# A change to a kernel

A Trainium2 kernel in raw Bass. Each change is traced through the code before it is run; then its result is given, and at the end why.

## The inputs

From the reference program:

~~~python
D_MODEL = 1024
BATCH = 1
SEQ = 512
DEPTH = 2
D_NSA = 512
D_LRU = 512
D_CONV = 512
D_MIX = D_NSA + D_LRU + D_CONV
HEAD_DIM = 64
N_HEADS = D_NSA // HEAD_DIM
N_KV = 2
N_REP = N_HEADS // N_KV
KV_W = N_KV * HEAD_DIM
L_CMP = 32
S_CMP = 16
CMP_HIDDEN = 256
L_SLC = 64
K_SEL = 16
WINDOW = 512
Q_BLOCK = 128
N_BRANCH = 3
ROPE_THETA = 10000.0
LRU_BLOCKS = 8
LRU_BLOCK_W = D_LRU // LRU_BLOCKS
LRU_CONV = 4
LRU_C = 8.0
CONV_K = 31
EPS = 1e-6
NEG = -1e30
FORCE = 1e4
COL_SIZES = (D_NSA, KV_W, KV_W, KV_W, KV_W, KV_W, KV_W, N_HEADS * N_BRANCH,
             D_NSA, D_LRU, D_LRU, D_CONV, D_CONV, D_CONV)
N_IN = D_NSA * 2 + KV_W * 6 + N_HEADS * N_BRANCH + D_LRU * 2 + D_CONV * 3
GRID_W = 64
MEM_LEN = 256
NEG_2 = -1e30
A_HEADS = 8
A_KV_HEADS = 2
B_HEADS = 8
B_KV_HEADS = 2
B_WINDOW = 128
C_HEADS = 8
C_Q_RANK = 256
C_KV_RANK = 128
C_NOPE = 64
C_ROPE = 32
C_V = 64
D_HEADS = 8
D_WIN_R = 8
D_WIN_C = 16
X_HEADS = 4
X_HEAD_DIM = 128
IN_AB = sum(AB_SIZES)
def setup_inputs(seed=0):
    out = dict(first_inputs(seed))
    for name, value in second_inputs(seed + 1).items():
        if name != "x":
            out[name + "_2"] = value
    return out
def setup_inputs(seed=0):
    import zlib
    import numpy as np
    out = dict(_drawn_inputs(seed))
    spreads = {}
    factors = {'norm_g': 3.485,
     'b_gate': 8.0,
     'cmp_pos': 8.0,
     'lru_b_a': 8.0,
     'lru_b_i': 8.0,
     'conv_dw_b': 3.587,
     'conv_ln_g': 6.511,
     'conv_ln_b': 7.163,
     'g_mix_2': 3.475,
     'g_qa_2': 8.0,
     'g_ka_2': 8.0,
     'sink_b_2': 64.0,
     'g_cq_2': 8.0,
     'g_ckv_2': 8.0,
     'rpb_d_2': 6.407,
     'g_xq_2': 7.287,
     'g_mem_2': 4.42}
    for name, (base, spread) in spreads.items():
        noise = np.random.default_rng([zlib.crc32(name.encode()), seed]).standard_normal(out[name].shape)
        drawn = base * np.exp(spread * noise) if base else spread * noise
        out[name] = __import__('jax').numpy.asarray(drawn.astype(out[name].dtype))
    for name, factor in factors.items():
        out[name] = (out[name] * factor).astype(out[name].dtype)
    return out
~~~

## The kernel

This version passes the check below. Parts that the changes do not touch are left out, as marked.

~~~python
from contextlib import ExitStack
import numpy as np
import concourse.bass as bass
from concourse import mybir
F32 = mybir.dt.float32
F32R = mybir.dt.float32r
I32 = mybir.dt.int32
ALU = mybir.AluOpType
ACT = mybir.ActivationFunctionType
AX = mybir.AxisListType
P = 128
T = 512
NT = T // P
D = 1024
DC = D // P
LAYERS = 2
HD = 64
# ... lines 18 to 21 left out
CONV_K = 31
# ... lines 23 to 32 left out
RAW_RING = 7
SPLIT_RING = 4
# ... lines 35 to 49 stand in the diff
HEAD_KINDS = ("q", "z_nsa", "qn", "qr")
class Strip:
    def __init__(self, part, kind, idx, weight, layer, col, chunks, operand, width=P, cols=T, twice=False, stat=None):
        self.part, self.kind, self.idx, self.weight, self.layer = part, kind, idx, weight, layer
        self.col, self.width, self.chunks, self.operand, self.cols = col, width, chunks, operand, cols
# ... lines 55 to 57 left out
        if kind in HEAD_KINDS:
            first = col - P * idx + HD * idx
            self.columns = np.concatenate([np.arange(first, first + HD), np.arange(first + 4 * HD, first + 5 * HD)])
class Piece:
    def __init__(self, at, k, m, w, strip):
        self.at, self.k, self.m, self.w, self.strip = at, k, m, w, strip
        self.whole = strip.whole
        self.pool = not self.whole and not (strip.part[0] in ("XK", "XV") and k)
def plan():
    strips = []
    def add(*a, **k):
# ... lines 69 to 75 stand in the diff
             ("z_nsa", 0), ("z_nsa", 1), ("z_nsa", 2), ("z_nsa", 3)]
        for kind, *i in b:
            if kind == "c":
                add(("B", l), "cmp1", tuple(i), "cmp_w1", (l, i[0]), P * i[1], 16, ("cmp", l, i[0]), cols=2 * N_CMP)
            elif kind == "d":
# ... lines 81 to 86 stand in the diff
            add(("OUT", l), "resid", c, "w_out", l, P * c, 12, ("mix", l), stat=("h1", l + 1) if l + 1 < LAYERS else ("h2", 0))
    for l in range(LAYERS):
# ... lines 89 to 120 left out
        for half in range(2):
# ... lines 122 to 128 left out
    at, pieces = 0, []
    for n, s in enumerate(strips):
        s.n, s.pieces = n, []
# ... lines 132 to 138 left out
def part_range(strips, part):
    ns = [s.n for s in strips if s.part == part]
    return range(ns[0], ns[-1] + 1)
# ... lines 142 to 149 left out
PARAM_AT = {}
# ... lines 151 to 166 left out
def build(nc, stream, x_in, mem_in, pos_in, par_in, const_in, extra_in, lruw_in, bias_in, out, counts):
    STRIPS, PIECES, _ = plan()
    new = {}
    first_pass = counts is None
    with ExitStack() as ctx:
# ... lines 172 to 178 left out
        def mark(topic, key=None, by=1):
            seen = new.setdefault(topic, {})
            seen["#"] = seen.get("#", 0) + by
            assert key is None or key not in seen, (topic, key)
            if key is not None:
                seen[key] = seen["#"]
            return sem(topic), by
        def after(topic, key=None):
            if key is None:
                return sem(topic), new[topic]["#"]
            if first_pass:
                return sem(topic), 1
            return sem(topic), counts[topic][key]
# ... lines 192 to 206 left out
        ybuf = sb("ybuf", [P, 12, T])
# ... lines 208 to 213 left out
        PAD = CONV_K - 1
        CONV_W = 4 * (PAD + T)
# ... lines 216 to 222 stand in the diff
        bank = [ctx.enter_context(nc.psum_tensor(f"bank{i}", [P, T], F32)) for i in range(8)]
        def C(name):
            a, w = CONST_AT[name]
            return consts[:, a:a + w]
        def PR(name, l=0, i=0, w=1):
            a, _ = PARAM_AT[(name, l)]
            return par[:, a + i:a + i + w]
# ... lines 230 to 253 left out
        def tiles(part):
# ... lines 255 to 281 left out
            elif kind in ("A2", "B2", "C2", "D2"):
                half = part[1]
                heads = range(8) if kind in ("A2", "B2") else range(4)
                for j in range(len(heads) // 2):
                    for i in range(NT):
                        for r in range(2):
# ... lines 288 to 312 left out
                            out.append(dict(q=q, k=k, nk=nk, mask=mask, scale=scale, sink=sink, gate=None, pv=pv,
                                            size=2, pos=r, width=HD, y=ybuf[:, yc, qs], chunks=[yc]))
# ... lines 315 to 337 left out
        u_lru, xc, lr, li, la, gb = tmp(0, T + 3), temp[:, T + 8:2 * T + 8], temp[:, 2 * T + 8:3 * T + 8], \
# ... lines 339 to 342 left out
        vraw = [tmp(4), tmp(5)]
        cmpf = temp[:, 6 * T:6 * T + 1024]
        hid = temp[:, 8 * T:8 * T + 124].rearrange("p (c n) -> p c n", c=2)
        vcr = temp[:, 8 * T + 124:8 * T + 186]
        kcr = temp[:, 8 * T + 186:8 * T + 248]
# ... lines 348 to 353 stand in the diff
        upb, actf = tmp(2), tmp(3)
        mstd = tmp(5, MEM)
# ... lines 356 to 371 left out
        UNITS = []
# ... lines 373 to 424 left out
        for i, step in enumerate(PROGRAM):
            if step[0] == "attend":
                FOLLOWS[step[1]] = next(part_range(STRIPS, st[1])[0] for st in PROGRAM[i:] if st[0] == "strips")
        TURNS = [s.n for s in STRIPS if s.kind in ("v_s", "v_w", "v", "vd", "ukv", "xv")]
# ... lines 429 to 451 stand in the diff
                PROGRAM[i] = ("end", ENDS)
                ENDS += 1
        def split_topic(p):
            return "weights_split_pool" if PIECES[p].pool else "weights_split"
        SLOT_OF, BEFORE_IN_SLOT, used = {}, {}, [None] * SPLIT_RING
        for p, q in enumerate(PIECES):
            if not q.whole:
# ... lines 459 to 464 stand in the diff
            return temp[:, (6 * T + MEM * h):(6 * T + MEM * h + MEM)]
        def mixed(name, k):
            return ybuf[:, mixed_chunk(name, k), :]
        def mixed_chunk(name, k):
            if name[0] == "mix":
                return (4, 0, 8)[k // 4] + k % 4
            return (k + 4) % 8 if name == ("mix2", 1) else k
        def extras(part):
            ex = {}
            def at(i, *stage):
                ex.setdefault(i, []).append(stage)
# ... lines 476 to 493 stand in the diff
                for k in range(4):
                    at(4 + k, "split", ("mix2", 0), k)
                for j in range(3):
                    at(8 * (j + 1) + 8, "split", ("mix2", 0), 4 + j)
# ... lines 498 to 542 left out
        def sums(t):
            at = 136 + t["size"] * (t["g"] % (SUMS // t["size"]))
# ... lines 545 to 571 left out
        def _(sp):
            sp.dma_start(par[:, :], par_in).then_inc(*mark("par_in", 0, 16))
            def load(p):
                q = PIECES[p]
                at, m, w = q.at, q.m, q.w
                if p >= RAW_RING:
                    last = p - RAW_RING
# ... lines 579 to 588 left out
            sp.dma_start(ybuf[:, 1, :].bitcast(I32), pos_in.partition_broadcast(P)).then_inc(*mark("pos_in", 0, 16))
            for p in range(STRIPS[2].pieces[0], len(PIECES)):
                load(p)
            for c in range(DC):
                sp.wait_ge(*after("y_out", c))
                sp.dma_start(out[P * c:P * c + P, :], ybuf[:, c, :]).then_inc(*mark("stored", c, 16))
            sp.wait_ge(*after("stored"))
        @block.tensor
        def _(pe):
# ... lines 598 to 601 left out
            def factor_sum(name):
                _, total, nt, at, _, _, _ = sums_of(name)
                if name == ("h1", 0):
                    pe.wait_ge(*after("const_in", 0))
                pe.wait_ge(*after("squares_added", (name, DC - 1)))
# ... lines 607 to 611 left out
            def factor_spread(name):
# ... lines 613 to 617 left out
                if name == ("h2", 0):
                    r = sums_of(("first", 0))[5]
# ... lines 620 to 631 stand in the diff
                    else:
                        pe.wait_ge(*after(split_topic(p), p))
                    for k in range(k0, k0 + m):
                        if k in between:
                            between[k]()
                        if fresh and s.operand[0] == "cmp":
                            pe.wait_ge(*after("cmp_blocks", s.operand[1:]))
                        elif fresh and s.operand[0] == "hid":
                            pe.wait_ge(*after("cmp_silu", (s.operand[1:], k)))
                        elif fresh:
                            pe.wait_ge(*after("operand", (s.operand, k)))
                        cols = slice((k - k0) * w, (k - k0) * w + w)
                        if s.whole:
                            ins = pe.matmul(dst, w_raw[:, p % RAW_RING, cols], whole_operand(s.operand, k), start=(k == 0), stop=(k == s.chunks - 1))
                        else:
                            j = SLOT_OF[p]
                            ins = three(dst, (w_hi[:, j, cols], w_lo[:, j, cols]), operand(s.operand, k), k == 0, k == s.chunks - 1)
                    ins.then_inc(*mark("weights_used", p))
            def side(n):
# ... lines 651 to 655 left out
                if s.n in TURNS:
                    src, _ = turn_src(s)
                    pe.wait_ge(*after("strip_taken", n))
# ... lines 659 to 663 left out
                if s.kind == "cmp2" and s.idx == 1:
                    pe.wait_ge(*after("strip_taken", n))
# ... lines 666 to 722 left out
            def attend(part):
                ts, between = ATT[part], extras(part)
                def scores(pair):
                    for t in pair:
# ... lines 727 to 733 stand in the diff
                            if x == 1:
                                ins.then_inc(*mark("scores", t["a"]))
                def turn(t):
# ... lines 737 to 739 left out
                        pe.wait_ge(*after("probs_copied", a - 2))
                    for b, (_, rows) in enumerate(t["pv"]):
# ... lines 742 to 750 stand in the diff
                                    stop=(branch == branches - 1 and last))
                    if last:
                        ins.then_inc(*mark("values", a))
# ... lines 754 to 761 stand in the diff
                            for t in pair:
                                value(t, b)
# ... lines 764 to 768 left out
                for i in range(len(ts) + OUT_LAG + 1):
                    if i % 2 == 0:
# ... lines 771 to 773 left out
                        if TURN_LAG <= s < len(pairs) + TURN_LAG:
                            for t in pairs[s - TURN_LAG]:
# ... lines 776 to 781 stand in the diff
                if kind in ("ln_sum", "ln_var"):
                    pe.wait_ge(*after("ln_added" if kind == "ln_sum" else "ln_squares", l))
                    for i in range(NT):
                        ins = pe.matmul(bank[0][:, i:i + 1], u_conv[:, 0, PAD + P * i:PAD + P * i + P], C("ones")[:, 0:1], start=True, stop=True)
                    ins.then_inc(*mark(kind, l))
                elif kind in ("ln_spread", "ln_spread_factor"):
                    pe.wait_ge(*after("ln_mean" if kind == "ln_spread" else "ln_factor", l))
                    f = LN_MEAN if kind == "ln_spread" else LN_R
# ... lines 790 to 794 left out
            def pe_end(k):
                pe.drain().then_inc(*mark("part_ended_pe", ("P", k)))
                pe.wait_ge(*after("part_ended_act", ("A", k)))
                pe.wait_ge(*after("part_ended", ("D", k)))
            seen = set()
            for step in PROGRAM:
                kind = step[0]
                if kind == "strips":
                    rng = part_range(STRIPS, step[1])
                    name = FACTOR.get(step[1])
                    for n in rng:
                        between = {}
                        if name is not None and n == rng[0] + 1:
                            between = {0: lambda: factor_sum(name), 3 * STRIPS[n].chunks // 4: lambda: factor_spread(name)}
# ... lines 809 to 820 left out
        def _(act):
            state = {"split": 0}
            def split_to(p_end):
                while state["split"] <= min(p_end, len(PIECES) - 1):
                    p = state["split"]
                    state["split"] += 1
                    if PIECES[p].whole:
                        continue
                    m, w, j = PIECES[p].m, PIECES[p].w, SLOT_OF[p]
                    act.wait_ge(*after(f"weights_in{p % RAW_RING}", p))
                    if BEFORE_IN_SLOT[p] is not None:
                        act.wait_ge(*after("weights_used", BEFORE_IN_SLOT[p]))
                    act.activation(w_hi[:, j, 0:m * w], w_raw[:, p % RAW_RING, 0:m * w], ACT.Copy
                                   ).then_inc(*mark("weights_high", p))
# ... lines 835 to 841 left out
            def norm(name, g, l, last):
                if name in LAST_USE:
                    act.wait_ge(*after("weights_used", last_of(LAST_USE[name])))
                for c in range(DC):
# ... lines 846 to 851 left out
                    else:
                        act.wait_ge(*after("strip_taken", SOURCE[name][c]))
# ... lines 854 to 866 left out
                act.wait_ge(*after("factor_spread", name))
                act.activation(mstd if name[0] == "mem" else rstd[:, :], bank[7][:, 0:P * nt], ACT.Copy).then_inc(*mark("factor_in", name))
# ... lines 869 to 876 stand in the diff
                    act.wait_ge(*after("strip_taken", n))
                    act.activation(gb, gb, ACT.Sigmoid).then_inc(*mark("glu_sig", n))
                elif k == "g":
                    act.wait_ge(*after("strip_taken", n))
                    act.activation(gsb, gsb, ACT.Sigmoid, bias=PR("b_gate", s.layer)[0:24, :]).then_inc(*mark("gates_sig", s.layer))
                elif k in ("qn", "kn", "cq", "ckv"):
                    act.wait_ge(*after("strip_taken", n))
# ... lines 884 to 886 left out
                elif k == "cmp1":
                    kv, c = s.idx
                    act.wait_ge(*after("strip_taken", n))
                    act.activation(hid[:, c, :], hid[:, c, :], ACT.Silu).then_inc(*mark("cmp_silu", (s.layer, c)))
                elif k == "pw2":
                    act.wait_ge(*after("strip_taken", n))
                    high(("mix", s.layer), 8 + s.idx, mixed(("mix", s.layer), 8 + s.idx))
                elif k == "resid" and s.stat is not None:
                    act.wait_ge(*after("strip_taken", n))
                    if s.stat == ("h2", 0):
                        x = x_t[:, s.idx, :]
                        square(("first", 0), s.idx, x)
                        act.wait_ge(*after("squares", (("first", 0), s.idx)))
                        act.activation(x, x, ACT.Copy, scale=PR("final_g", 0, s.idx)).then_inc(*mark("x_gained", s.idx))
# ... lines 901 to 908 left out
                elif k == "cmp2" and s.idx == 0:
                    act.wait_ge(*after("strip_taken", n))
                    act.activation(kc_hi[:, :, 0:N_CMP], kcr.rearrange("p (g n) -> p g n", g=2), ACT.Copy
                                   ).then_inc(*mark("kc_high", s.layer[0]))
                elif k in ("qd", "kd", "xq", "xk"):
                    act.wait_ge(*after("strip_taken", n))
# ... lines 915 to 944 left out
            def roped(n):
                s = STRIPS[n]
                for u in s.units:
                    dst = UNITS[u][1]
                    if isinstance(dst, int):
                        rows = 96 if s.kind == "uq" else P
                        act.wait_ge(*after("roped", u))
                        act.activation(side_hi[0:rows, dst, :], rr[0:rows, :], ACT.Copy).then_inc(*mark("roped_high", u))
# ... lines 953 to 955 left out
            def late(n):
# ... lines 957 to 961 left out
                if s.kind == "u_lru":
                    l, c = s.layer, s.idx
                    act.wait_ge(*after("lru_b2", (l, c)))
                    act.activation(lr, lr, ACT.Sqrt).then_inc(*mark("lru_root", (l, c)))
            def attend(part):
                ts, between = ATT[part], extras(part)
# ... lines 968 to 977 left out
                def copy(t):
                    a = t["a"]
                    act.wait_ge(*after("probs_turned", a))
                    if a >= PT_RING:
                        act.wait_ge(*after("values", a - PT_RING))
# ... lines 983 to 999 stand in the diff
                elif kind == "ln_silu":
                    act.wait_ge(*after("ln_scaled", (l, c)))
                    act.activation(acc[:, c, :], acc[:, c, :], ACT.Silu, scale=PR("ln_g", l, c), bias=PR("ln_b", l, c)
# ... lines 1003 to 1006 left out
            def split(name, k):
                g = Y_GROUP.get((name, mixed_chunk(name, k)))
                if g is not None:
                    act.wait_ge(*after("outputs_taken", g))
                high(name, k, mixed(name, k))
            def load_bias(half):
                act.dma_start(bias_t.rearrange("p h a b -> p (h a b)"), bias_in[half]).then_inc(*mark("bias_in", half, 16))
            def sines():
                act.wait_ge(*after("angles", 0))
                act.activation(sin_t[:, :], ybuf[:, 2, :], ACT.Sin).then_inc(*mark("sines", 0))
                act.activation(cos_t[:, :], ybuf[:, 3, :], ACT.Sin).then_inc(*mark("sines", 1))
            def act_end(k):
                act.drain().then_inc(*mark("part_ended_act", ("A", k)))
# ... lines 1020 to 1080 left out
        def _(dve):
            state = {"split": 0}
            def settle(ins):
                ins.then_inc(*mark("dve_step"))
                dve.wait_ge(*after("dve_step"))
            def split_to(p_end):
                while state["split"] <= min(p_end, len(PIECES) - 1):
                    p = state["split"]
                    state["split"] += 1
                    if PIECES[p].whole or PIECES[p].pool:
                        continue
                    n, j = PIECES[p].m * PIECES[p].w, SLOT_OF[p]
                    dve.wait_ge(*after("weights_high", p))
                    dve.tensor_tensor(w_lo[:, j, 0:n], w_raw[:, p % RAW_RING, 0:n], w_hi[:, j, 0:n].bitcast(F32), ALU.subtract
                                      ).then_inc(*mark("weights_split", p))
# ... lines 1096 to 1121 left out
            def factor(name):
                _, _, nt, at, v, r, t = sums_of(name)
                r1 = sums_of(("first", 0))[5]
                if name == ("h2", 0):
                    factor(("first", 0))
                    dve.wait_ge(*after("factor", ("first", 0)))
# ... lines 1128 to 1132 left out
                else:
                    dve.tensor_scalar(v, bank[7][:, at:at + nt], 1.0 / D, EPS, ALU.mult, ALU.add).then_inc(*mark("mean_square", name))
# ... lines 1135 to 1144 left out
            def scaled(n, dst, rows=P, factor=None):
                s = STRIPS[n]
                f = rstd if factor is None else factor
                return dve.tensor_tensor(dst, bank[n % 2][0:rows, 0:s.cols], f[0:rows, 0:s.cols], ALU.mult)
            def evac(n):
                s = STRIPS[n]
# ... lines 1151 to 1158 stand in the diff
                    scaled(n, u_lru[:, LRU_K - 1:]).then_inc(*mark("strip_taken", n))
                    dve.wait_ge(*after("strip_taken", n))
                    w = lambda j: PR("lru_conv_w", l, 4 * c + j)
                    settle(dve.tensor_scalar(xc, u_lru[:, 0:T], w(0), PR("lru_conv_b", l, c), ALU.mult, ALU.add))
# ... lines 1163 to 1167 left out
                elif k == "glu_b":
                    scaled(n, gb).then_inc(*mark("strip_taken", n))
                elif k == "glu_a":
                    l, c = s.layer, s.idx
                    u = u_conv[:, c, PAD:]
                    scaled(n, u).then_inc(*mark("strip_taken", n))
                    dve.wait_ge(*after("strip_taken", n))
# ... lines 1175 to 1177 left out
                elif k in ("q", "k_s", "k_w", "k_c", "qr", "kr", "krope"):
                    rows = 96 if k == "krope" else P
                    scaled(n, raw[n % 2][0:rows, :], rows).then_inc(*mark("strip_taken", n))
                elif k == "uq":
                    dve.tensor_copy(raw[n % 2][0:96, :], src[0:96, :]).then_inc(*mark("strip_taken", n))
                elif k in ("v_s", "v_w", "v", "vd"):
                    scaled(n, turn_src(s)[0]).then_inc(*mark("strip_taken", n))
                elif k == "v_c":
                    scaled(n, vcb).then_inc(*mark("strip_taken", n))
                elif k == "g":
                    scaled(n, gsb, 24).then_inc(*mark("strip_taken", n))
                elif k in ("qn", "kn", "cq", "ckv"):
                    scaled(n, HN(n)).then_inc(*mark("strip_taken", n))
                elif k == "cmp1":
                    dve.tensor_copy(hid[:, s.idx[1], :], src[:, 0:62]).then_inc(*mark("strip_taken", n))
                elif k == "cmp2":
                    l = s.layer[0]
                    if s.idx == 0:
                        dve.tensor_copy(kcr, src[:, 0:62]).then_inc(*mark("strip_taken", n))
# ... lines 1197 to 1204 left out
                        dve.tensor_copy(vcr, src[:, 0:62]).then_inc(*mark("strip_taken", n))
                elif k == "pw2":
                    c = 8 + s.idx
                    dve.tensor_tensor(ybuf[:, c, :], src[:, :], ybuf[:, c, :], ALU.mult).then_inc(*mark("strip_taken", n))
                elif k == "resid":
                    dve.tensor_tensor(x_t[:, s.idx, :], src[:, :], x_t[:, s.idx, :], ALU.add).then_inc(*mark("strip_taken", n))
# ... lines 1211 to 1220 left out
                    dve.tensor_copy(vraw4[:, i, :], src[:, :]).then_inc(*mark("strip_taken", n))
# ... lines 1222 to 1235 left out
            def head_factor(n):
                w, size, v, r, t = head_sums(n)
# ... lines 1238 to 1305 left out
            def rope(n):
                s = STRIPS[n]
                for u in s.units:
                    dst = UNITS[u][1]
# ... lines 1310 to 1328 left out
            def later(n):
                if STRIPS[n].kind in ("qn", "kn"):
                    rope(n)
                if STRIPS[n].kind == "u_lru":
# ... lines 1333 to 1341 stand in the diff
                    head_norm(n)
                if s.kind == "u_lru":
# ... lines 1344 to 1347 left out
                    dve.scalar_tensor_tensor(out=lr, in0=xc, scalar=1.0, in1=lr, op0=ALU.add, op1=ALU.mult).then_inc(*mark("lru_b2", (l, c)))
            def cmp_blocks(l, kv):
                if kv == 1:
                    dve.wait_ge(*after("weights_used", last_of(cmp_strip(l, 0, 1))))
                pos = PR("cmp_pos", l, 32 * kv, 32).rearrange("p (a k) -> p a k", a=2)
                dst = cmpf[:, 0:992].rearrange("p (k g n) -> p k g n", k=16, g=2)
# ... lines 1354 to 1362 left out
            def attend(part):
                ts, between = ATT[part], extras(part)
# ... lines 1365 to 1392 left out
                        ins = dve.tensor_scalar(e, e, total, None, ALU.mult)
                    ins.then_inc(*mark("probs", a))
# ... lines 1395 to 1401 stand in the diff
                        ins = dve.tensor_copy(t["y"], o if w == HD else o.rearrange("p (r q) -> p r q", r=2))
                    ins.then_inc(*mark("outputs_taken", g))
                for i in range(len(ts) + OUT_LAG + 1):
                    if i == OUT_LAG + 3:
                        split_to(last_of(FOLLOWS[part]))
                    if i < len(ts):
                        maxed(ts[i])
                    if NORM_LAG <= i < len(ts) + NORM_LAG:
# ... lines 1410 to 1424 stand in the diff
                elif kind == "ln_centre":
                    dve.wait_ge(*after("ln_spread", l))
                    dve.tensor_tensor(acc[:, c, :], acc[:, c, :], bank[0][:, :], ALU.subtract).then_inc(*mark("ln_centred", (l, c)))
                elif kind == "ln_factor":
                    dve.wait_ge(*after("ln_var", l))
# ... lines 1430 to 1435 left out
                    dve.tensor_tensor(LN_R, LN_R, LN_T, ALU.mult).then_inc(*mark("ln_factor", l))
                elif kind == "ln_scale":
                    dve.wait_ge(*after("ln_spread_factor", l))
                    dve.tensor_tensor(acc[:, c, :], acc[:, c, :], bank[0][:, :], ALU.mult).then_inc(*mark("ln_scaled", (l, c)))
                elif kind == "ln_split":
                    low(("un", l), c, acc[:, c, :])
            def dve_end(k):
                dve.drain().then_inc(*mark("part_ended", ("D", k)))
# ... lines 1444 to 1469 stand in the diff
                ang, k, r, rc = (ybuf[:, i, :] for i in range(4))
                settle(dve.tensor_copy(ang, k.bitcast(I32)))
# ... lines 1472 to 1483 left out
                half = float(np.float32(np.pi / 2))
# ... lines 1485 to 1554 left out
        def _(pool):
            def settle(ins):
                ins.then_inc(*mark("pool_step"))
                pool.wait_ge(*after("pool_step"))
# ... lines 1559 to 1568 left out
            def layer_norm(l):
                pool.wait_ge(*after("conv_taps", l))
                s = [u_conv[:, c, PAD:] for c in range(4)]
                pool.tensor_tensor(s[0], acc[:, 0, :], acc[:, 1, :], ALU.add).then_inc(*mark("ln_pool"))
                pool.tensor_tensor(s[1], acc[:, 2, :], acc[:, 3, :], ALU.add).then_inc(*mark("ln_pool"))
                pool.wait_ge(*after("ln_pool"))
                pool.tensor_tensor(s[0], s[0], s[1], ALU.add).then_inc(*mark("ln_added", l))
                for c in range(4):
                    pool.wait_ge(*after("ln_centred", (l, c)))
                    pool.tensor_tensor(s[c], acc[:, c, :], acc[:, c, :], ALU.mult).then_inc(*mark("ln_pool"))
                for a, b in ((0, 1), (2, 3), (0, 2)):
# ... lines 1580 to 1586 stand in the diff
                    pool.wait_ge(*after("weights_high", p))
                    pool.tensor_tensor(w_lo[:, j, 0:n], w_raw[:, p % RAW_RING, 0:n], w_hi[:, j, 0:n].bitcast(F32), ALU.subtract
                                       ).then_inc(*mark("weights_split_pool", p))
                if p == last_of(1):
# ... lines 1591 to 1594 left out
def shape_constants():
# ... lines 1596 to 1611 left out
    pos = np.arange(T)
# ... lines 1613 to 1629 left out
def pack_weights(a):
    strips, pieces, size = plan()
# ... lines 1632 to 1636 left out
    for s in strips:
        if isinstance(s.weight, tuple):
            name, half = s.weight
# ... lines 1640 to 1651 left out
def pack_params(a):
# ... lines 1653 to 1655 left out
    def put(name, l, v):
        at, w = PARAM_AT[(name, l)]
        out[:v.shape[0], at:at + w] = v
    for l in range(LAYERS):
# ... lines 1660 to 1664 left out
        pos = a["cmp_pos"][l].reshape(2, 16, 2, HD).transpose(3, 0, 2, 1).reshape(HD, 64)
# ... lines 1666 to 1714 left out
~~~

## The check

Each version is built for the chip and then run in the instruction-level simulator with its race detector on. The run must end, and the outputs must be finite and agree with the reference within bounds. A version can fail by a data race, a semaphore race, a deadlock, NaN or inf, wrong values, a read of memory that it has not written, or a refusal by the build. The simulator fills memory that was never written with NaN and refuses most reads of bytes that still belong to an earlier tile. The race detector takes semaphore waits and drains, with what follows from them, as order. Queue order serves between TensorE's matmuls and transposes, except in the row-tile case below; on another engine it does not order a compute instruction's write after an earlier compute instruction's read, whatever the distance. It also counts as data races, when nothing orders them, two engines on one PSUM bank and 32-partition quadrant, reads included; two matmuls from different row tiles of one tiling mode into one bank and quadrant; and two Pool instructions in which different Q7 cores both read or both write the same 16 partitions, the cores being counted from each operand's start partition. A wait on an engine's compute instruction covers its earlier compute instructions. Most reads of SBUF or PSUM bytes last written under another tensor's name are refused, padding included.

## Change 1, to the kernel above

~~~diff
--- before.py
+++ after.py
@@ -35,15 +35,16 @@
 TURN_LAG = 2
 VALUE_LAG = 3
 OUT_LAG = 7
-LN_TILES = 54
+LN_TILES = 60
 NORM_LAG = 2
 LOW_LAG = 2
 E_RING = 6
 PT_RING = 4
-SCORES = (1, 2, 3)
 SUMS = 24
-TAPS = {"A": [0, 0, 0, 0, 3] + 3 * [6, 1, 6, 1, 3],
-        "B": [5, 0, 5, 1, 5, 1, 1, 0, 4, 1, 5, 1, 5, 1, 5, 2, 5, 5, 6, 6, 6]}
+TAPS = {"A": [0, 0, 1] + 3 * [0, 5, 1],
+        "B": [5, 0, 5, 1, 5, 1, 1, 0, 4, 1, 5, 1, 5, 1, 5, 2, 5, 5, 6, 6, 5],
+        "NSA": [0, 0, 0] + 12 * [1, 1, 1, 0]}
+FILL_STEPS = [3, 5, 6, 8, 9, 11, 12, 14, 15, 17, 18, 20, 21, 23, 24, 26]
 COLS = dict(zip(
     ("q", "k_c", "v_c", "k_s", "v_s", "k_w", "v_w", "g", "z_nsa", "u_lru", "z_lru", "glu_a", "glu_b", "z_conv"),
     np.cumsum([0, 512, 128, 128, 128, 128, 128, 128, 24, 512, 512, 512, 512, 512]).tolist()))
@@ -69,7 +70,7 @@
         strips.append(Strip(*a, **k))
     for l in range(LAYERS):
         for c in range(4):
-            for kind in ("z_lru", "u_lru", "glu_b", "glu_a", "z_conv"):
+            for kind in ("u_lru", "glu_b", "glu_a"):
                 add(("A", l), kind, c, "w_in", l, COLS[kind] + P * c, DC, ("h1", l))
         b = [("k_c", 0), ("v_c", 0), ("q", 0), ("c", 0, 0), ("q", 1), ("c", 0, 1), ("q", 2), ("d", 0), ("q", 3), ("c", 1, 0),
              ("k_s", 0), ("c", 1, 1), ("v_s", 0), ("d", 1), ("k_w", 0), ("g", 0), ("v_w", 0),
@@ -81,6 +82,8 @@
                 add(("B", l), "cmp2", i[0], "cmp_w2", (l, i[0]), 0, 2, ("hid", l, i[0]), width=HD, cols=2 * N_CMP, twice=True)
             else:
                 add(("B", l), kind, i[0], "w_in", l, COLS[kind] + P * i[0], DC, ("h1", l))
+        for kind, c in [(k, c) for half in (0, 2) for k in ("z_lru", "z_conv") for c in (half, half + 1)]:
+            add(("Z", l), kind, c, "w_in", l, COLS[kind] + P * c, DC, ("h1", l))
         for c in range(4):
             add(("PW", l), "pw2", c, "conv_w_pw2", l, P * c, 4, ("un", l))
         for c in range(DC):
@@ -216,7 +219,7 @@
         conv_area = sb("conv_area", [P, CONV_W + 5 * T])
         u_conv = conv_area[:, 0:CONV_W].rearrange("p (c t) -> p c t", c=4)
         acc = conv_area[:, CONV_W:CONV_W + 4 * T].rearrange("p (c t) -> p c t", c=4)
-        TEMP = 11 * T
+        TEMP = 12 * T
         temp = sb("temp", [P, TEMP])
         def tmp(i, n=T):
             return temp[:, i * T:i * T + n]
@@ -348,6 +351,7 @@
         gsb = temp[0:24, 9 * T:10 * T]
         hs, hm, vcb = [tmp(6), tmp(7)], tmp(5), tmp(9)
         krb = tmp(10)
+        zl = [tmp(10), tmp(11)]
         E = [tmp(i) for i in range(E_RING)]
         PT = [tmp(E_RING + i) for i in range(PT_RING)]
         gbuf = [tmp(0), tmp(1)]
@@ -429,23 +433,33 @@
         for i, n in enumerate(TURNS):
             STRIPS[n].turn = i
         ATT, Y_GROUP, at_tile, at_group = {}, {}, 0, 0
-        held = {}
+        held, emptied = {}, {}
         for step in PROGRAM:
             if step[0] == "attend":
                 ts = tiles(step[1])
                 family = {"NSA": ("mix", step[1][1]), "X2": ("mix3", step[1][1]), "A2": ("mix2", 0), "B2": ("mix2", 0)}.get(step[1][0], ("mix2", 1))
                 for t in ts:
                     t["a"], t["g"] = at_tile, at_group
-                    banks = SCORES if step[1][0] == "NSA" and at_tile - ts[0]["a"] < LN_TILES else SCORES + (0,)
+                    t["first"], t["last"] = t["pos"] == 0, t["pos"] == t["size"] - 1
+                    nsa = step[1][0] == "NSA"
+                    banks = (1, 2, 3, 0) if not nsa else (2, 3, 7) if at_tile - ts[0]["a"] < LN_TILES else (2, 3, 7, 1)
+                    t["out"] = 6 if nsa or at_group % 2 == 0 else 7
+                    t["emptied"] = emptied.get(t["out"])
+                    if t["last"]:
+                        emptied[t["out"]] = at_group
                     t["bank"] = banks[(at_tile - ts[0]["a"]) % len(banks)]
                     t["held"] = held.get(t["bank"])
                     held[t["bank"]] = at_tile
-                    t["first"], t["last"] = t["pos"] == 0, t["pos"] == t["size"] - 1
                     at_tile += 1
                     at_group += t["last"]
                     for c in t["chunks"]:
                         Y_GROUP[family, c] = t["g"]
                 ATT[step[1]] = ts
+        FILL, FILL_AT = {}, {}
+        for l in range(LAYERS):
+            FILL["NSA", l] = part_range(STRIPS, ("Z", l))
+            ps = [p for n in FILL["NSA", l] for p in STRIPS[n].pieces]
+            FILL_AT["NSA", l] = {2 * s: p for s, p in zip(FILL_STEPS, ps)}
         ENDS = 0
         for i, step in enumerate(PROGRAM):
             if step[0] == "end":
@@ -459,6 +473,9 @@
                 SLOT_OF[p] = len(SLOT_OF) % SPLIT_RING
                 BEFORE_IN_SLOT[p] = used[SLOT_OF[p]]
                 used[SLOT_OF[p]] = p
+        def fill_done(part, i):
+            p = FILL_AT.get(part, {}).get(i - 2)
+            return None if p is None or PIECES[p].strip.pieces[-1] != p else PIECES[p].strip.n
         def last_of(n):
             return STRIPS[min(n, len(STRIPS) - 1)].pieces[-1]
         def XV(h):
@@ -476,18 +493,20 @@
             kind = part[0]
             if kind == "NSA":
                 l = part[1]
-                at(8, "ln_sum", l)
-                at(10, "ln_mean", l)
-                at(12, "ln_spread", l)
+                at(31, "z_silu", l, 0)
+                at(56, "z_silu", l, 1)
+                at(55, "ln_sum", l)
+                at(57, "ln_mean", l)
+                at(59, "ln_spread", l)
+                at(75, "ln_var", l)
+                at(77, "ln_factor", l)
+                at(80, "ln_spread_factor", l)
                 for c in range(4):
-                    at(14 + c, "ln_centre", l, c)
-                    at(44 + c, "ln_scale", l, c)
+                    at(61 + c, "ln_centre", l, c)
+                    at(82 + c, "ln_scale", l, c)
                     at(96 + c // 2, "ln_silu", l, c)
                     at(98 + c // 2, "ln_split", l, c)
                     at(66 + c, "split", ("mix", l), c)
-                at(35, "ln_var", l)
-                at(37, "ln_factor", l)
-                at(41, "ln_spread_factor", l)
                 for j in range(3):
                     at(24 * (j + 1) + 10, "split", ("mix", l), 4 + j)
             elif kind == "B2":
@@ -620,12 +639,12 @@
                     for i in range(nt):
                         ins = pe.matmul(bank[5][:, P * i:P * i + P], r[:, i:i + 1].to_broadcast([P, P]), ident, start=True, stop=True)
                     ins.then_inc(*mark("first_spread", 0))
-            def strip(n, fresh, between):
+            def strip(n, fresh, between, only=None):
                 s = STRIPS[n]
-                if n >= 2:
+                if n >= 2 and only in (None, s.pieces[0]):
                     pe.wait_ge(*after("strip_taken", n - 2))
                 dst = bank[n % 2][0:s.out, 0:s.cols]
-                for p in s.pieces:
+                for p in s.pieces if only is None else (only,):
                     k0, m, w = PIECES[p].k, PIECES[p].m, PIECES[p].w
                     if s.whole:
                         pe.wait_ge(*after(f"weights_in{p % RAW_RING}", p))
@@ -727,7 +746,7 @@
                         if t["held"] is not None:
                             pe.wait_ge(*after("maxed", t["held"]))
                         if part[0] == "NSA" and t["a"] == ts[LN_TILES]["a"]:
-                            pe.wait_ge(*after("ln_scaled", (part[1], 3)))
+                            pe.wait_ge(*after("strip_taken", FILL[part][-1]))
                     for x, y in ((0, 0), (0, 1), (1, 0)):
                         for t in pair:
                             ins = pe.matmul(score_bank(t), t["q"][x], t["k"][y], start=(x + y == 0), stop=(x == 1))
@@ -742,9 +761,9 @@
                         ins = pe.transpose(bank[4 + a % 2][0:rows, P * b:P * b + P], E[a % E_RING][:, P * b:P * b + rows], ident)
                     ins.then_inc(*mark("probs_turned", a))
                 def value(t, b):
-                    a, g, w, r = t["a"], t["g"], t["width"], t["pos"] % 2
+                    a, w, r = t["a"], t["width"], t["pos"] % 2
                     v, rows = t["pv"][b]
-                    dst = bank[6 + g % 2][HD * r:HD * r + HD, 0:P] if w == HD else bank[6 + g % 2][:, P * r:P * r + P]
+                    dst = bank[t["out"]][HD * r:HD * r + HD, 0:P] if w == HD else bank[t["out"]][:, P * r:P * r + P]
                     branches, branch = t["size"] // 2, t["pos"] // 2
                     last = b == len(t["pv"]) - 1
                     ins = pe.matmul(dst, v, PT[a % PT_RING][0:rows, P * b:P * b + P], start=(branch == 0 and b == 0),
@@ -754,8 +773,8 @@
                 def values(pair):
                     for t in pair:
                         pe.wait_ge(*after("probs_copied", t["a"]))
-                        if t["first"] and t["g"] >= 2:
-                            pe.wait_ge(*after("outputs_taken", t["g"] - 2))
+                        if t["first"] and t["emptied"] is not None:
+                            pe.wait_ge(*after("outputs_taken", t["emptied"]))
                     blocks = range(len(pair[0]["pv"]))
                     if pair[0]["width"] == HD:
                         for b in blocks:
@@ -776,6 +795,9 @@
                                 turn(t)
                         if VALUE_LAG <= s < len(pairs) + VALUE_LAG:
                             values(pairs[s - VALUE_LAG])
+                    if i in FILL_AT.get(part, ()):
+                        p = FILL_AT[part][i]
+                        strip(PIECES[p].strip.n, False, {}, p)
                     for stage in between.get(i, ()):
                         extra_stage(*stage)
             def extra_stage(kind, l, c=None):
@@ -869,8 +891,12 @@
             def evac(n):
                 s = STRIPS[n]
                 k = s.kind
-                if k in ("z_lru", "z_conv", "z_nsa"):
-                    c = s.idx + {"z_nsa": 0, "z_lru": 4, "z_conv": 8}[k]
+                if k == "z_lru":
+                    z = zl[s.idx % 2]
+                    act.wait_ge(*after("strip_taken", n))
+                    act.activation(z, z, ACT.Silu).then_inc(*mark("z_silu", n))
+                elif k in ("z_conv", "z_nsa"):
+                    c = s.idx + {"z_nsa": 0, "z_conv": 8}[k]
                     act.wait_ge(*after("strip_taken", n))
                     act.activation(ybuf[:, c, :], ybuf[:, c, :], ACT.Silu).then_inc(*mark("z_silu", n))
                 elif k == "glu_b":
@@ -983,17 +1009,28 @@
                     rows, n = t["pv"][0][1], P * len(t["pv"])
                     act.activation(PT[a % PT_RING][0:rows, 0:n], bank[4 + a % 2][0:rows, 0:n], ACT.Copy).then_inc(*mark("probs_copied", a))
                 for i in range(len(ts) + OUT_LAG + 1):
-                    if i == OUT_LAG + 3:
+                    if i == (max(FILL_AT[part]) + 4 if part in FILL_AT else OUT_LAG + 3):
                         split_to(last_of(FOLLOWS[part]))
+                    if part in FILL_AT and i == 0:
+                        split_to(STRIPS[FILL[part][0]].pieces[-1])
                     if 2 * TURN_LAG <= i < len(ts) + 2 * TURN_LAG:
                         copy(ts[i - 2 * TURN_LAG])
                     if i < len(ts):
                         exps(ts[i])
+                    if i in FILL_AT.get(part, ()):
+                        split_to(min(FILL_AT[part][i] + 2, last_of(FILL[part][-1])))
                     for stage in between.get(i, ()):
                         extra_stage(*stage)
             def extra_stage(kind, l, c=None):
                 if kind == "split":
+                    if l[0] == "mix" and c == 0:
+                        act.wait_ge(*after("weights_used", last_of(FILL["NSA", l[1]][-1])))
+                    if l[0] == "mix" and c < 4:
+                        act.wait_ge(*after("z_mixed", (l[1], c)))
                     split(l, c)
+                elif kind == "z_silu":
+                    for n in FILL["NSA", l][4 * c:4 * c + 4]:
+                        evac(n)
                 elif kind == "ln_factor":
                     act.wait_ge(*after("ln_mean_square", l))
                     act.activation(LN_R, LN_V, ACT.Sqrt).then_inc(*mark("ln_root", l))
@@ -1151,8 +1188,10 @@
                 k = s.kind
                 dve.wait_ge(*after("weights_used", last_of(n)))
                 src = bank[n % 2]
-                if k in ("z_lru", "z_conv", "z_nsa"):
-                    c = s.idx + {"z_nsa": 0, "z_lru": 4, "z_conv": 8}[k]
+                if k == "z_lru":
+                    scaled(n, zl[s.idx % 2]).then_inc(*mark("strip_taken", n))
+                elif k in ("z_conv", "z_nsa"):
+                    c = s.idx + {"z_nsa": 0, "z_conv": 8}[k]
                     scaled(n, ybuf[:, c, :]).then_inc(*mark("strip_taken", n))
                 elif k == "u_lru":
                     l, c = s.layer, s.idx
@@ -1333,9 +1372,7 @@
                     l, c = STRIPS[n].layer, STRIPS[n].idx
                     dve.wait_ge(*after("lru_root", (l, c)))
                     settle(dve.tensor_tensor(lr, lr, li, ALU.mult))
-                    settle(dve.tensor_tensor_scan(xc, la, lr, 0.0, ALU.mult, ALU.add))
-                    dve.wait_ge(*after("z_silu", n - 1))
-                    settle(dve.tensor_tensor(ybuf[:, 4 + c, :], xc, ybuf[:, 4 + c, :], ALU.mult))
+                    settle(dve.tensor_tensor_scan(ybuf[:, 4 + c, :], la, lr, 0.0, ALU.mult, ALU.add))
             def late(n):
                 s = STRIPS[n]
                 if ends_norm(s):
@@ -1395,7 +1432,7 @@
                 def output(t):
                     g, w = t["g"], t["width"]
                     dve.wait_ge(*after("values", t["a"]))
-                    o = bank[6 + g % 2][:, 0:P if w == HD else 2 * P]
+                    o = bank[t["out"]][:, 0:P if w == HD else 2 * P]
                     if t["gate"] is not None:
                         ins = dve.tensor_tensor(t["y"], o, t["y"], ALU.mult)
                     else:
@@ -1410,15 +1447,24 @@
                         normed(ts[i - NORM_LAG])
                     if OUT_LAG <= i < len(ts) + OUT_LAG and ts[i - OUT_LAG]["last"]:
                         output(ts[i - OUT_LAG])
+                    if fill_done(part, i) is not None:
+                        evac(fill_done(part, i))
                     for stage in between.get(i - LOW_LAG, ()):
-                        if stage[0] in ("split", "ln_split"):
+                        if stage[0] in ("split", "ln_split", "z_silu"):
                             extra_stage(*stage)
                     for stage in between.get(i, ()):
-                        if stage[0] not in ("split", "ln_split"):
+                        if stage[0] not in ("split", "ln_split", "z_silu"):
                             extra_stage(*stage)
+                    taps(part, i)
             def extra_stage(kind, l, c=None):
                 if kind == "split":
                     low(l, c, mixed(l, c))
+                elif kind == "z_silu":
+                    for n in FILL["NSA", l][4 * c:4 * c + 2]:
+                        y = ybuf[:, 4 + STRIPS[n].idx, :]
+                        dve.wait_ge(*after("z_silu", n))
+                        dve.tensor_tensor(y, y, zl[STRIPS[n].idx % 2], ALU.mult).then_inc(*mark("z_mixed", (l, STRIPS[n].idx)))
+                        dve.wait_ge(*after("z_mixed", (l, STRIPS[n].idx)))
                 elif kind == "ln_mean":
                     dve.wait_ge(*after("ln_sum", l))
                     dve.tensor_scalar(LN_MEAN, bank[0][:, 0:NT], 1.0 / 512, None, ALU.mult).then_inc(*mark("ln_mean", l))
@@ -1444,26 +1490,28 @@
                 dve.wait_ge(*after("part_ended_pe", ("P", k)))
                 dve.wait_ge(*after("part_ended_act", ("A", k)))
             def taps(part, i):
-                if part[0] in TAPS:
-                    before = 0 if part[0] == "A" else sum(TAPS["A"])
-                    a = before + sum(TAPS[part[0]][:i])
-                    b = a + TAPS[part[0]][i]
-                else:
+                if part[0] not in TAPS or i >= len(TAPS[part[0]]):
                     return
                 l = part[1]
-                for t in range(a, b):
+                kinds = list(TAPS)
+                a = sum(sum(TAPS[k]) for k in kinds[:kinds.index(part[0])]) + sum(TAPS[part[0]][:i])
+                banked = sum(TAPS["A"]) + sum(TAPS["B"]) - 1
+                def home(t):
+                    c, j = t // CONV_K, t % CONV_K
+                    return bank[2][:, :] if t < banked and j < CONV_K - 1 else acc[:, c, :]
+                for t in range(a, a + TAPS[part[0]][i]):
                     c, j = t // CONV_K, t % CONV_K
                     w = PR("dw_w", l, CONV_K * c + j)
-                    run = bank[2][:, :]
+                    if j == 0:
+                        ins = dve.tensor_scalar(home(t), u_conv[:, c, 0:T], w, PR("dw_b", l, c), ALU.mult, ALU.add)
+                    else:
+                        ins = dve.scalar_tensor_tensor(out=home(t), in0=u_conv[:, c, j:j + T], scalar=w, in1=home(t - 1),
+                                                       op0=ALU.mult, op1=ALU.add)
                     if t == 4 * CONV_K - 1:
-                        dve.scalar_tensor_tensor(out=acc[:, c, :], in0=u_conv[:, c, j:j + T], scalar=w, in1=run,
-                                                 op0=ALU.mult, op1=ALU.add).then_inc(*mark("conv_taps", l))
+                        ins.then_inc(*mark("conv_taps", l))
                         dve.wait_ge(*after("conv_taps", l))
-                    elif j == 0:
-                        settle(dve.tensor_scalar(run, u_conv[:, c, 0:T], w, PR("dw_b", l, c), ALU.mult, ALU.add))
                     else:
-                        settle(dve.scalar_tensor_tensor(out=acc[:, c, :] if j == CONV_K - 1 else run, in0=u_conv[:, c, j:j + T], scalar=w,
-                                                        in1=run, op0=ALU.mult, op1=ALU.add))
+                        settle(ins)
             def tables():
                 dve.wait_ge(*after("const_in", 0))
                 dve.wait_ge(*after("pos_in", 0))
@@ -1580,7 +1628,7 @@
                     pool.wait_ge(*after("ln_pool"))
                     ins = pool.tensor_tensor(s[a], s[a], s[b], ALU.add)
                     ins.then_inc(*(mark("ln_pool") if a + b != 2 else mark("ln_squares", l)))
-            ends = {part_range(STRIPS, ("B", l))[-1]: l for l in range(LAYERS)}
+            ends = {part_range(STRIPS, ("Z", l))[-1]: l for l in range(LAYERS)}
             for p, q in enumerate(PIECES):
                 if q.pool:
                     n, j = q.m * q.w, SLOT_OF[p]
~~~

### Trace

1. The hunks in order, without judgement.
 - Constants: LN_TILES 54 to 60, SCORES removed, TAPS gains "NSA", FILL_STEPS has 16 entries.
 - plan(): "A" keeps u_lru, glu_b, glu_a; z_lru and z_conv move to a new part "Z" (8 strips per layer).
 - TEMP becomes 12*T; `zl` is tmp(10), tmp(11).
 - Scheduling: NSA scores use banks (2,3,7), then (2,3,7,1) from tile 60; NSA outputs use bank 6 only, with `emptied`; FILL and FILL_AT are built.
 - `fill_done`; the LN stages move to 55–85; `z_silu` stages at 31 and 56.
 - PE: `strip(..., only)`, the tile-60 wait becomes `strip_taken` of the last Z strip, fills are issued inside attend.
 - ACT: z_lru evac on `zl`, `split_to` calls, new waits in "split".
 - DVE: z_lru evac, scan straight to ybuf, fill evacs, `z_mixed`, taps with `home`.
 - Pool: `ends` keyed on "Z".

2. Taps count. "A" sums to 1+3*6 = 19, "B" to 69, "NSA" to 12*3 = 36; the total is 124 = 4*31. `banked` = 87, so tap 87 reads bank 2 and writes acc, and every NSA tap stays in acc. The NSA list has 51 entries; its last group sits at indices 47, 48, 49, so `conv_taps` is posted at DVE step 49. The count closes.

3. Fill schedule. `{2 * s: p}` gives PE steps 6, 10, 12, 16, 18, 22, 24, 28, 30, 34, 36, 40, 42, 46, 48, 52. The split of a strip into pieces is left out; 16 steps for 8 strips fit two pieces each. Strip-closing steps are then 10, 16, 22, 28, 34, 40, 46, 52, and `fill_done` (at `i - 2`) makes DVE evacuate at 12, 18, 24, 30, 36, 42, 48, 54.

4. Which bank does each fill use? `dst = bank[n % 2]`. A has 12 strips, B has 21 (17 plus four z_nsa), Z 8, PW 4, OUT 8: 53 per layer. With layer 0 at n = 0, Z is 33..40; layer 1's Z is 86..93. Since 53 is odd, the last Z strip falls on bank 0 in one layer and bank 1 in the other, whatever the common start. By these numbers, strip 40 of layer 0 is on bank 0.

5. Does the first piece wait for its bank? Strip 33 waits `strip_taken` 31, strip 34 waits 32, and strip 40 waits 38. A second piece needs no new wait: same accumulation, and Tensor queue order holds. Scores before tile 60 avoid banks 0 and 1; tile 63, the first on bank 1, comes after the new wait at tile 60. These fills are covered against the scores.

6. Is `zl` reused safely? DVE evacuates strips 33 and 34 at 12 and 18; ACT applies Silu in stage 31 after `strip_taken`; DVE multiplies at 33 after `z_silu` and waits on `z_mixed`. Strip 37 overwrites zl[0] at DVE step 36. PT ends at tmp(9), so zl does not meet it. The multiply has two SBUF inputs, legal on VectorE. ACT's stage 31 waits on DVE step 30, which waits on PE step 28; no cycle appears there.

7. Does bank 6 alone still have its release? A group's first tile waits `outputs_taken` for `t["emptied"]`, the previous group on that bank. The group is recorded only on `t["last"]`, so the value is the preceding group. Closed by that wait.

8. Now bank 0 under the layer norm. The LN matmul at stage 55 is
 `pe.wait_ge(*after("ln_added" if kind == "ln_sum" else "ln_squares", l))`, then matmuls into `bank[0][:, i:i + 1]`. In layer 0, is DVE's read of bank 0 for strip 40 (step 54, `scaled(n, ybuf[:, c, :])`) finished before that write?

9. `ln_added` comes from Pool after `pool.wait_ge(*after("conv_taps", l))`, posted at DVE step 49. A wait on it covers DVE work through step 49, thus the evacuation at 48 (strip 39) but not the one at 54 (strip 40). The lines that call `layer_norm` are left out; the change to `ends` ties it to the Z strips, whose Pool split waits on `weights_high`, an ACT event, and not on `strip_taken`.

10. Could another PE wait up to step 55 imply DVE step 54? At i = 54, s = 27.
 - Turn takes pair 25 (tiles 50, 51). Their probs are DVE steps 52 and 53, because NORM_LAG is 2.
 - Scores take tiles 54, 55 in a three-bank ring: held tiles 51, 52, maxed at DVE steps 51 and 52.
 - Values take tiles 48, 49: `probs_copied` at ACT steps 52 and 53, and an `outputs_taken` from an older group.
 Step 55 is odd and adds no pair. So PE knows DVE only through step 53.

11. The wait that would cover it, `pe.wait_ge(*after("strip_taken", FILL[part][-1]))`, is met at tile 60, PE step 60, after stages 55 and 59. ACT's wait on strip 40 is in its stage 56, and its result reaches PE later still. Strip 40's matmul is ordered before DVE's read, but the reverse edge, read before the `ln_sum` write, is absent. The Trainium skill's PSUM page says two engines touching one bank and quadrant must be guarded by semaphore, by bank rather than by address, and that the hardware does not stall them.

12. The other layer: strip 93 is on bank 1 and strip 92 on bank 0, evacuated at step 48, before `conv_taps` at 49. There `ln_sum` is ordered. The fault belongs to the layer whose last Z strip is even.

13. Remaining places. `ln_spread` (59) waits on `ln_mean` at DVE step 57, after 54, so only `ln_sum` is exposed. ACT's "split" for mix at 66 waits on `z_mixed` from DVE step 33; chunks 2 and 3 need the multiplies at DVE 58, before 68. The PW strips follow attend on PE, by which time the scores on bank 1 were consumed through the probs waits. No other fault shows in the printed lines.

14. Forecast: the `ln_sum` matmul into bank 0 at PE step 55 is unordered with VectorE's evacuation of the last fill strip from bank 0 at step 54 in one layer. No printed wait joins them, so the detector should report a data race, ahead of any wrong value it might cause. The remaining doubt is the left-out lines of `plan()` and of Pool's call.

Verdict before the run: it fails with a data race (chance of passing: 14 in 100).

### Result

The version failed with a data race.

~~~text
PsumBankConflict: PSUM bank conflict (core 0): PE WRITE(bank0) and the earlier DVE READ(bank0) both use PSUM bank 0, partitions 0-31, and nothing orders them: the earlier instruction is DVE instruction #529 and engine PE is only synchronized with DVE instructions through #528.
Prior Instruction I-21039 : DVE TensorTensor wait:S[s_weights_used]>=88 out=[dt.float32@ybuf_set+5632:[[6144, 128], [1, 512]]] in=[dt.float32@bank0_set:[[512, 128], [1, 512]], dt.float32@rstd_set:[[512, 128], [1, 512]]] op=AluOpType.mult  update:S[s_strip_taken]++1
Current Instruction I-3146 :  PE Matmult wait:S[s_ln_added]>=1 out=[dt.float32@bank0_set:[[512, 128], [1, 1]]] in=[dt.float32@consts_set+128:[[1154, 128], [1, 1]], dt.float32@conv_area_set+30:[[4728, 128], [1, 128]]] start_tensor_calc=True stop_tensor_calc=True tile_size=(128, 128) tile_position=(0, 0) 
~~~

## Trying a fix

Steps 8 to 11 found it. DVE #529 reads bank0 into ybuf at 5632 = 11*512, z_conv chunk 3, strip 40; the PE write waits only on ln_added and knows DVE through #528. A repair needs strip_taken of the last fill strip before ln_sum.

~~~diff
--- before.py
+++ after.py
@@ -803,4 +803,6 @@
             def extra_stage(kind, l, c=None):
                 if kind in ("ln_sum", "ln_var"):
+                    if kind == "ln_sum":
+                        pe.wait_ge(*after("strip_taken", FILL["NSA", l][-1]))
                     pe.wait_ge(*after("ln_added" if kind == "ln_sum" else "ln_squares", l))
                     for i in range(NT):
~~~

The wait puts the step 54 evacuation before the step 55 write in both layers. That evacuation needs scores from PE step 54 and weights used at step 52, both issued earlier, so no cycle arises. No buffer or count changes. Later stages write bank 0 only after DVE results. The remaining risk is a second fault after step 55, in the splits at 58 and later or in layer 1, where some buffer lines are left out. Chance of passing: 80 in 100.

The patched version passed the check.

The run confirms that the added wait orders strip 40's read before `ln_sum`; it was not run on a chip. The patch cures the fault and keeps the fills. Layer 1's last strip, 93, is on bank 1, so there the wait is not needed for bank 0. No other place to mend shows; the same wait at tile 60 is now redundant.

## Why change 1 failed

The deciding rule is in the check and on the Trainium skill's PSUM page: two engines on one bank and quadrant need a semaphore between them, and the chip does not stall them. An overlap there would raise a collision and can corrupt the read; not run.

Before the change no strips ran inside attend, and the taps (54 + 70 = 124) ended in part B, so `conv_taps` likely came after the last bank-0 evacuation; that loop is left out.

The trace in hindsight. Steps 8, 9 and 11 decided it and hold, as does step 10's finding that no other wait covers the evacuation.

Step 10 is false in "an `outputs_taken` from an older group" and "PE knows DVE only through step 53". `emptied` holds the preceding group on bank 6, and with three branches the size is likely 6 (`branches = t["size"] // 2`; the NSA size is left out). Tile 48 then opens a group and waits for tile 47's output, at 47 + 7 = step 54. `output` stands just before `evac`, which fits a PE synchronized up to the instruction directly in front of the read.

Step 9 left open Pool's unprinted call; the failing run shows that no cover came from there, and the patched version passes with that call untouched.

To carry over. When strips are moved into a loop beside other users of a PSUM bank, check that each later matmul into that bank is ordered after the last evacuation from it, by a wait or a drain, directly or through other engines, and work out the strip's bank parity in every layer.
